# A change to a kernel

A Trainium2 kernel in raw Bass for eight cores. Each change is traced through the code before it is run; then its result is given, and at the end why.

## The inputs

From the reference program:

~~~python
D_MODEL = 1024
BATCH = 32
SEQ = 256
DEPTH = 2
DEC_BATCH = 8
DEC_SEQ = 1024
PAST_LEN = 256
GRID_W = 64
N_LRU_LAYERS = (DEPTH + 1) // 2
N_CM_LAYERS = DEPTH // 2
LRU_WIDTH = D_MODEL
LRU_HEADS = 16
LRU_HEAD_DIM = LRU_WIDTH // LRU_HEADS
CONV_WIDTH = 4
LRU_C = 8.0
CHUNK = 128
CM_WIDTH = D_MODEL
CM_GROUPS = 8
CM_GROUP_DIM = CM_WIDTH // CM_GROUPS
D_FF = int(math.ceil(8 * D_MODEL / 3 / 256) * 256)
N_MOD = 6
EPS = 1e-6
kernel_name = "hybrid_rglru_chunkmlp_diffusion_step"
def setup_inputs(seed: int = 0) -> dict:
    key = jax.random.key(seed)
    ks = iter(jax.random.split(key, 40))
    def nrm(shape, scale):
        return jax.random.normal(next(ks), shape, jnp.float32) * scale
    def gain(shape):
        return 1.0 + nrm(shape, 0.05)
    D, W, F = D_MODEL, LRU_WIDTH, D_FF
    u = jax.random.uniform(next(ks), (N_LRU_LAYERS, 2, W), jnp.float32, 0.9, 0.999)
    s = u ** (1.0 / LRU_C)
    lam = jnp.log(s) - jnp.log1p(-s)
    return {
        "x_prompt": nrm((BATCH, SEQ, D), 1.0),
        "x_sample": nrm((DEC_BATCH, DEC_SEQ, D), 1.0),
        "state_lru": nrm((DEC_BATCH, N_LRU_LAYERS, 2, W), 1.0),
        "c": nrm((DEC_BATCH, D), 1.0),
        "c_ctx": nrm((D,), 1.0),
        "mod_w": nrm((DEPTH, D, N_MOD * D), 0.5 * D ** -0.5),
        "mod_b": nrm((DEPTH, N_MOD * D), 0.02),
        "norm_mix": gain((DEPTH, D)),
        "norm_ffn": gain((DEPTH, D)),
        "lru_w_in": nrm((N_LRU_LAYERS, D, 2 * W), D ** -0.5),
        "lru_conv_w": nrm((N_LRU_LAYERS, CONV_WIDTH, W), CONV_WIDTH ** -0.5),
        "lru_conv_b": nrm((N_LRU_LAYERS, W), 0.02),
        "lru_ga_w": nrm((N_LRU_LAYERS, 2, LRU_HEADS, LRU_HEAD_DIM, LRU_HEAD_DIM), LRU_HEAD_DIM ** -0.5),
        "lru_ga_b": nrm((N_LRU_LAYERS, 2, W), 0.02),
        "lru_gx_w": nrm((N_LRU_LAYERS, 2, LRU_HEADS, LRU_HEAD_DIM, LRU_HEAD_DIM), LRU_HEAD_DIM ** -0.5),
        "lru_gx_b": nrm((N_LRU_LAYERS, 2, W), 0.02),
        "lru_lambda": lam,
        "lru_w_out": nrm((N_LRU_LAYERS, W, D), W ** -0.5),
        "cm_w_in": nrm((N_CM_LAYERS, D, 2 * CM_WIDTH), D ** -0.5),
        "cm_b_in": nrm((N_CM_LAYERS, 2 * CM_WIDTH), 0.02),
        "cm_ln_g": gain((N_CM_LAYERS, CM_WIDTH)),
        "cm_ln_b": nrm((N_CM_LAYERS, CM_WIDTH), 0.02),
        "cm_w_s": nrm((N_CM_LAYERS, CM_GROUPS, CHUNK, CHUNK), CHUNK ** -0.5),
        "cm_b_s": gain((N_CM_LAYERS, CM_GROUPS, CHUNK)),
        "cm_w_out": nrm((N_CM_LAYERS, CM_WIDTH, D), CM_WIDTH ** -0.5),
        "ffn_w_gate": nrm((DEPTH, D, F), D ** -0.5),
        "ffn_w_up": nrm((DEPTH, D, F), D ** -0.5),
        "ffn_w_down": nrm((DEPTH, F, D), F ** -0.5),
        "final_norm": gain((D,)),
    }
~~~

## The kernel

This version passes the check below. Parts that the changes do not touch are left out, as marked.

~~~python
import numpy as np
import concourse.bass as bass
import concourse.mybir as mybir
from concourse.bass_utils import run_bass_kernel_spmd
from contextlib import ExitStack
F32 = mybir.dt.float32
BF16 = mybir.dt.bfloat16
AF = mybir.ActivationFunctionType
ALU = mybir.AluOpType
NCORES = 8
D = 1024
KC = 8
T = 2048
TT = 512
HT = 1024
FF = 2816
# ... lines 17 to 24 left out
def R_GAB(z, c=0): return 176 + z * 8 + c
def R_GXB(z, c=0): return 192 + z * 8 + c
def R_LAM(z, c=0): return 208 + z * 8 + c
def R_BINU(c=0): return 224 + c
def R_LNG(c=0): return 232 + c
# ... lines 30 to 36 stand in the diff
    def __init__(self):
        self.w = None
        self.r = []
class _H:
    def __init__(self, call):
        self.call = call
    def then_inc(self, sem, n):
        self.call.append((sem, n))
# ... lines 45 to 52 left out
    def activation(self, *a, **k):
        return self._rec("activation", a, k)
# ... lines 55 to 60 left out
    def dma_start(self, *a, **k):
        return self._rec("dma_start", a, k)
    def matmul(self, *a, **k):
        return self._rec("matmul", a, k)
# ... lines 65 to 68 left out
    def tensor_copy(self, *a, **k):
        return self._rec("tensor_copy", a, k)
# ... lines 71 to 76 left out
    def transpose(self, *a, **k):
        return self._rec("transpose", a, k)
# ... lines 79 to 108 left out
class Prog:
    def __init__(self):
        self.tasks = []
        self.prio = 1
    def _add(self, eng, fns, rd, wr, extra, dur, prio, func=None, nbytes=0, dsem=None):
# ... lines 114 to 116 left out
        t.dur, t.func, t.nbytes, t.dsem = dur, func, nbytes, dsem
# ... lines 118 to 140 left out
    def op(self, eng, fn, rd=(), wr=(), extra=(), dur=0.7, prio=None, func=None):
        return self._add(eng, [fn], rd, wr, extra, dur, prio, func)
    def group(self, fns, rd=(), wr=(), extra=(), n=512, prio=None, dur=None):
        if dur is None:
            dur = len(fns) * (n / 2.4 + 2.5) / 1000.0
        return self._add("pe", fns, rd, wr, extra, dur, prio)
    def dma(self, eng, dsem, fn, rd=(), wr=(), extra=(), nbytes=0, prio=None):
        return self._add(eng, [fn], rd, wr, extra, 0.9 if eng == "pool" else 0.1, prio, None, nbytes, dsem)
# ... lines 149 to 201 left out
        order.sort(key=lambda t: (t.start, t.seq))
        return order
    def emit(self, order, sems, dsems):
        q = {e: [] for e in ("pe", "act", "dve", "pool", "sp")}
        count = {e: 0 for e in q}
        dcount = {n: 0 for n in dsems}
        known = {e: {} for e in q}
        for t in order:
# ... lines 210 to 212 left out
            for d in t.deps:
                if e == "pe" and d.eng == "pe" and d.dsem is None:
                    continue
                key, val = d.tok
# ... lines 217 to 219 left out
            for key, (val, d) in items:
                if kn.get(key, 0) >= val:
                    continue
                sem = sems[key] if key in sems else dsems[key]
                q[e].append([["wait_ge", (sem, val), {}]])
# ... lines 225 to 229 left out
            if t.dsem is not None:
                dcount[t.dsem] += 16
                t.tok = (t.dsem, dcount[t.dsem])
                t.last.then_inc(dsems[t.dsem], 16)
# ... lines 234 to 240 left out
def snapshot(ress):
    out = set()
    for r in ress:
        if r.w is not None:
            out.add(r.w)
        out.update(r.r)
    return list(out)
class Ring:
    def __init__(self, P, slots):
        self.P, self.slots, self.k = P, slots, 0
    def load(self, fn, nbytes, prio=None):
        name, tile, res = self.slots[self.k % len(self.slots)]
# ... lines 253 to 256 left out
class Banks:
    def __init__(self, ids):
        self.ids, self.i = ids, 0
    def __call__(self):
        b = self.ids[self.i % len(self.ids)]
        self.i += 1
        return b
def emit_program(P, A):
    x_fm, h, FS, MS, reg = A["x_fm"], A["h"], A["FS"], A["MS"], A["reg"]
    rstd, tmpn, tff, pcol, dcol = A["rstd"], A["tmpn"], A["tff"], A["pcol"], A["dcol"]
    pb = A["pb"]
    banks = [pb[:, i, :] for i in range(8)]
    identF, onesB = A["identF"], A["onesB"]
    XR = {(m, tt): Res() for m in range(KC) for tt in range(4)}
    HR = {(m, tt): Res() for m in range(KC) for tt in range(4)}
    FSR = {(j, tl): Res() for j in range(8) for tl in range(2)}
    MSR = {(m, tl): Res() for m in range(KC) for tl in range(2)}
    BANK = [Res() for _ in range(8)]
    RSTD = [Res(), Res()]
    TMPN = [Res(), Res()]
    TFF = [Res() for _ in range(4)]
    CONST = Res()
# ... lines 279 to 281 left out
    ringM = Ring(P, slotsM)
    ringG = Ring(P, ringF.slots + [("rg%d" % i, MS[:, 2 * i:2 * i + 2, :].rearrange("p a b -> p (a b)"), Res()) for i in range(4)])
    ringP = Ring(P, slotsM + [("rt%d" % i, tff[:, i, :].bitcast(BF16), TFF[i]) for i in (1, 2, 3)])
    rot = {"n": 0, "t": 0, "s": 0}
    def nxt(key, n):
        i = rot[key] % n
        rot[key] += 1
        return i
    def tsl(tt):
        return slice(tt * TT, (tt + 1) * TT)
    def col(r, n=1):
        return pcol[:, r:r + n]
    P.prio = 0
    P.op("pool", lambda e: e.memset(identF[:], 0.0), wr=[CONST], dur=0.3)
    P.op("pool", lambda e: e.affine_select(out=identF[:], in_=identF[:], compare_op=ALU.not_equal, fill=1.0,
                                           base=0, pattern=[[-1, 128]], channel_multiplier=1), wr=[CONST], dur=0.3)
    P.op("pool", lambda e: e.memset(onesB[:], 1.0), wr=[CONST], dur=0.3)
    P.op("pool", lambda e: e.memset(A["mhalf"][:, 0:1], -0.5), wr=[CONST], dur=0.2)
    P.op("pool", lambda e: e.memset(A["mhalf"][:, 1:2], EPS), wr=[CONST], dur=0.2)
    P.op("pool", lambda e: e.memset(A["onesrowF"][:], 1.0), wr=[CONST], dur=0.2)
# ... lines 302 to 314 stand in the diff
    P.op("act", lambda e: e.activation(out=dcol[:, SPT:SPT + 16], in_=col(R_LAM(0), 16), func=AF.Exp, scale=-1.0),
         rd=[CONST], wr=[CONST], dur=0.3)
    P.op("act", lambda e: e.activation(out=dcol[:, SPT:SPT + 16], in_=dcol[:, SPT:SPT + 16], func=AF.Ln, bias=1.0),
         rd=[CONST], wr=[CONST], dur=0.3)
    P.op("dve", lambda e: e.tensor_scalar(out=dcol[:, NSP4:NSP4 + 16], in0=dcol[:, SPT:SPT + 16], scalar1=-4.0, scalar2=None,
                                          op0=ALU.mult), rd=[CONST], wr=[CONST], dur=0.2)
    P.op("dve", lambda e: e.tensor_scalar(out=dcol[:, HGA:HGA + 32], in0=col(R_GAB(0), 32), scalar1=0.5, scalar2=None,
                                          op0=ALU.mult), rd=[CONST], wr=[CONST], dur=0.2)
    P.op("dve", lambda e: e.tensor_scalar(out=dcol[:, H0X2:H0X2 + 16], in0=col(R_ST(0), 16), scalar1=2.0, scalar2=None,
                                          op0=ALU.mult), rd=[CONST], wr=[CONST], dur=0.2)
    P.prio = 1
    modT, amod = A["modT"], A["amod"]
    def mod_piece(l, G, kc, prio=None, ring=ringF):
        def desc(slot):
            return slot, A["d_modw"][l, kc * 128:(kc + 1) * 128, G * 2048:(G + 1) * 2048]
        wv, wres = ring.load(desc, 1 << 20, prio=prio)
# ... lines 331 to 336 stand in the diff
        ti = 0
        tv = tff[:, ti, :]
        P.op("dve", lambda e: e.tensor_copy(out=tv, in_=banks[7][:]), rd=[BANK[7]], wr=[TFF[ti]], prio=0)
        P.group([(lambda e, q=q: e.transpose(out=banks[7][:, q * 128:(q + 1) * 128], in_=tv[:, q * 128:(q + 1) * 128],
                                             identity=identF[:])) for q in range(4)], rd=[TFF[ti], CONST], wr=[BANK[7]], prio=0)
# ... lines 342 to 347 left out
        if G == 0:
            for g in range(2):
                P.op("dve", lambda e: e.scalar_tensor_tensor(out=amod[:, l, 0, :, g], in0=modT[:, l, 8:16, g], scalar=1.0,
                                                             in1=col(R_NMIX(l), 8), op0=ALU.add, op1=ALU.mult),
                     rd=[CONST], wr=[MODR[l][G]], dur=0.2, prio=0)
        if G == 2:
            for g in range(2):
                P.op("dve", lambda e: e.scalar_tensor_tensor(out=amod[:, l, 1, :, g], in0=modT[:, l, 32:40, g], scalar=1.0,
                                                             in1=col(R_NFFN(l), 8), op0=ALU.add, op1=ALU.mult),
# ... lines 357 to 385 stand in the diff
                 rd=[XR[(m, tt)] for m in range(2 * q, 2 * q + 2)], wr=[HR[(m, tt)] for m in range(2 * q, 2 * q + 2)], dur=1.04)
        b = gb()
        P.group([(lambda e, kc=kc: e.matmul(banks[b], lhsT=onesB[:], rhs=h[:, kc, tsl(tt)], start=(kc == 0),
                                            stop=(kc == KC - 1))) for kc in range(KC)],
                rd=[HR[(m, tt)] for m in range(KC)] + [CONST], wr=[BANK[b]])
        u = tt % 2
        P.op("act", lambda e: e.activation(out=rstd[:, u, :], in_=banks[b], func=AF.Ln, bias=epsc, scale=1.0 / D),
             rd=[BANK[b], CONST], wr=[RSTD[u]], func="ln")
        P.op("act", lambda e: e.activation(out=rstd[:, u, :], in_=rstd[:, u, :], func=AF.Exp, scale=-0.5), wr=[RSTD[u]], func="exp")
# ... lines 395 to 397 left out
    def norm_apply(l, kind, tt):
# ... lines 399 to 401 left out
        for kc in range(KC):
            ti = nxt("n", 2)
            tv = tmpn[:, ti, :]
            P.op("dve", lambda e: e.scalar_tensor_tensor(
                out=tv, in0=x_fm[:, kc, tsl(tt)], scalar=amod[:, l, kind, kc, g:g + 1], in1=rstd[:, u, :],
                op0=ALU.mult, op1=ALU.mult), rd=[XR[(kc, tt)], RSTD[u], MODR[l][G2]], wr=[TMPN[ti]], dur=0.75)
            P.op("act", lambda e: e.activation(
                out=h[:, kc, tsl(tt)], in_=tv, func=AF.Identity, bias=modT[:, l, jsh * 8 + kc, g:g + 1], scale=1.0),
                rd=[TMPN[ti], MODR[l][G1]], wr=[HR[(kc, tt)]], dur=0.72)
    def resid(l, jgate, m, tt, b, prio=None):
        g = tt // 2
        P.op("dve", lambda e: e.scalar_tensor_tensor(out=x_fm[:, m, tsl(tt)], in0=banks[b], scalar=modT[:, l, jgate * 8 + m, g:g + 1],
                                                     in1=x_fm[:, m, tsl(tt)], op0=ALU.mult, op1=ALU.add),
# ... lines 415 to 422 stand in the diff
        for m in range(KC):
            wv, wres = w128(key, m * 128)
            for tl in range(2):
                b = gb()
                P.group([(lambda e, kc=kc: e.matmul(banks[b], lhsT=wv[:, kc, :], rhs=MS[:, kc, tsl(tl)],
                                                    start=(kc == 0), stop=(kc == KC - 1))) for kc in range(KC)],
                        rd=[wres] + [MSR[(kc, tl)] for kc in range(KC)], wr=[BANK[b]])
                resid(l, 2, m, 2 * hf + tl, b)
    def out_proj_tl(l, key, hf, gb):
# ... lines 432 to 446 stand in the diff
    BF = Banks([0, 1, 2, 3])
    BM = Banks([4, 5, 6])
    def ffn(l, hf, extra=(), mods=(), after=None):
        mods = list(mods)
        first = [True]
        tts = (2 * hf, 2 * hf + 1)
        for (j0, j1) in FGROUPS:
            nj = j1 - j0
            for jp in range(j0, j1, 2):
# ... lines 456 to 463 stand in the diff
                    jj = jp + mm - j0
                    for tl, tt in enumerate(tts):
                        bs = []
                        for wv, wres in w:
                            b = BF()
                            bs.append(b)
                            P.group([(lambda e, kc=kc: e.matmul(banks[b], lhsT=wv[:, kc, mm * 128:(mm + 1) * 128],
                                                                rhs=h[:, kc, tsl(tt)], start=(kc == 0), stop=(kc == KC - 1)))
# ... lines 472 to 476 left out
                        P.op("dve", lambda e: e.scalar_tensor_tensor(out=tv, in0=tv, scalar=1.0, in1=banks[bs[0]],
                                                                     op0=ALU.add, op1=ALU.mult),
                             rd=[BANK[bs[0]]], wr=[TFF[ti]], dur=0.75, prio=1)
                        P.op("dve", lambda e: e.tensor_tensor(out=FS[:, jj, tsl(tl)], in0=tv, in1=banks[bs[1]], op=ALU.mult),
                             rd=[BANK[bs[1]], TFF[ti]], wr=[FSR[(jj, tl)]], extra=extra, dur=0.7, prio=1)
                if mods:
                    mod_piece(*mods.pop(0), prio=2)
            last = after is not None and j1 == 22
# ... lines 485 to 492 stand in the diff
                for mm in range(2):
                    for tl in tls:
                        b = BF()
                        P.group([(lambda e, jj=jj: e.matmul(banks[b], lhsT=wv[:, jj, mm * 128:(mm + 1) * 128],
                                                            rhs=FS[:, jj, tsl(tl)], start=(jj == 0), stop=(jj == nj - 1)))
                                 for jj in range(nj)], rd=[wres] + [FSR[(jj, tl)] for jj in range(nj)], wr=[BANK[b]], prio=5)
                        resid(l, 5, pi * 2 + mm, 2 * hf + tl, b, prio=1)
# ... lines 500 to 513 left out
    xcb = reg[:, o:o + 512].bitcast(BF16); o += 512
    T1 = [reg[:, o:o + 1024], reg[:, o + 1024:o + 2048]]; o += 2048
    T2 = [reg[:, o:o + 1024], reg[:, o + 1024:o + 2048]]; o += 2048
    T3 = [reg[:, o:o + 1024], reg[:, o + 1024:o + 2048]]; o += 2048
    dcv = reg[:, o:o + 512].bitcast(BF16).rearrange("p (u k n) -> p u k n", u=2, k=4); o += 512
    xc = reg[:, o:o + 1024]; o += 1024
# ... lines 520 to 537 left out
    class LRes:
        def __init__(self):
            self.xr, self.xc, self.xcb = Res(), Res(), Res()
            self.T1, self.T2, self.T3 = [Res(), Res()], [Res(), Res()], [Res(), Res()]
        def all(self):
            return [self.xr, self.xc, self.xcb] + self.T1 + self.T2 + self.T3
    LR = [LRes() for _ in range(3)]
    DCV, GWR = [Res(), Res()], [Res(), Res()]
# ... lines 546 to 552 stand in the diff
        else:
            sets = [(LSet(0, 1024), [LR[0], LR[1]])]
        for S, rs in sets:
            P.op("pool", lambda e: e.memset(S.xr, 0.0), wr=[r.xr for r in rs], extra=extra, dur=1.0)
        k = 0
        for c in range(KC):
            u = c % 2
            wx, wxres = w128("d_lru_w_in", c * 128, ring)
# ... lines 561 to 574 left out
            for un in ([0], [1]) if hf == 0 else ([0, 1],):
                S, rs = sets[k % len(sets)]
# ... lines 577 to 579 left out
                rxr, rxc, rxcb = [r.xr for r in rs], [r.xc for r in rs], [r.xcb for r in rs]
                r1, r2, r3 = ([[r.T1[z] for r in rs] for z in range(2)], [[r.T2[z] for r in rs] for z in range(2)],
# ... lines 582 to 594 left out
                for i, tl in enumerate(un):
                    b = gbf()
                    if hf == 0:
                        rk = lambda kk: xs3[:, :, kk:kk + 256]
                        ov = banks[b].rearrange("p (s w) -> p s w", w=256)
                    else:
                        rk = lambda kk: S.xr[:, i * TT + kk:i * TT + kk + TT]
                        ov = banks[b]
# ... lines 603 to 610 stand in the diff
                            b = gbg()
                            isl = slice(i * TT, (i + 1) * TT)
                            P.group([lambda e: e.matmul(banks[b], lhsT=gw[:, u, idx, :], rhs=S.xcb[:, isl], start=True, stop=True)],
# ... lines 614 to 624 stand in the diff
                for z in range(2):
                    P.op("act", lambda e: e.activation(out=S.T2[z], in_=S.T2[z], func=AF.Sqrt, bias=1.0, scale=-1.0),
                         wr=r2[z], dur=0.15 + 0.45 * w, func="sqrt")
                    P.op("dve", lambda e: e.tensor_tensor(out=S.T3[z], in0=S.T3[z], in1=S.T2[z], op=ALU.mult), rd=r2[z],
                         wr=r3[z], dur=0.1 + 0.56 * w)
                    if hf == 0:
                        a4 = S.T1[z].rearrange("p (s w) -> p s w", w=256)
                        P.op("dve", lambda e: e.memset(a4[:, :, 0 if z == 0 else 255], 0.0), wr=r1[z], dur=0.1)
# ... lines 633 to 637 left out
                    P.op("dve", lambda e: e.tensor_tensor_scan(out=dirn(S.T2[z]), data0=dirn(S.T1[z]), data1=dirn(S.T3[z]),
                                                               initial=ini, op0=ALU.mult, op1=ALU.add),
                         rd=r1[z] + r3[z] + [CONST], wr=r2[z], dur=0.1 + 1.12 * w)
                    if hf == 0:
                        h4 = S.T2[z].rearrange("p (s w) -> p s w", w=256)
                        P.op("pool", lambda e: e.tensor_scalar(out=stfm[:, c, 2 * un[0]:2 * un[0] + 2, z], in0=h4[:, :, 255 if z == 0 else 0],
# ... lines 644 to 668 stand in the diff
    VG, VTM = [[Res(), Res()], [Res(), Res()]], [Res(), Res()]
    CRES = WVR + [CCR, WSTR, BINR] + VG[0] + VG[1] + VTM
    cmx = {}
    def cm_setup(gb):
        ex = snapshot(LRES)
        cmx["ex"] = ex
        lnb_row = vg[0][0:1, :]
        bs_row = vg[1][0:1, :].rearrange("p (g n) -> p g n", n=128)
        rs_row = tmpn[0:1, :, :].rearrange("p a b -> p (a b)").rearrange("p (g n) -> p g n", n=128)
# ... lines 678 to 695 stand in the diff
                                              rhs=wsT[:, q * 4 + g, :], start=True, stop=True)) for g in range(4)],
                    rd=[WSTR, CONST], wr=[BANK[b]], n=128)
            P.op("dve", lambda e: e.tensor_copy(out=rs_row[:, q * 4:q * 4 + 4, :], in_=banks[b][0:1, :].rearrange("p (g n) -> p g n", n=128)),
                 rd=[BANK[b]], wr=TMPN)
        for q in range(2):
            b = gb()
            fns = []
# ... lines 703 to 713 left out
    def cm(hf, gb):
# ... lines 715 to 724 left out
        for j in range(8):
            u = j % 2
            tl = j // 4
            tt = 2 * hf + tl
            jsl = slice(hf * HT + j * 128, hf * HT + (j + 1) * 128)
            lsl = slice(j * 128, (j + 1) * 128)
            st = stats[:, u, :]
            for q in range(2):
                b = gb()
                fns = [(lambda e, kc=kc: e.matmul(banks[b], lhsT=h[:, kc, jsl], rhs=wvt[:, kc, q * 512:(q + 1) * 512],
# ... lines 735 to 741 stand in the diff
                     rd=[VG[u][q]], wr=[STAT[u]])
            P.op("dve", lambda e: e.bn_aggr(out=st[:, 12:14], in_=st[:, 0:12]), wr=[STAT[u]], dur=0.21)
            P.op("dve", lambda e: e.tensor_scalar(out=st[:, 14:15], in0=st[:, 13:14], scalar1=EPS, scalar2=None, op0=ALU.add),
                 wr=[STAT[u]], dur=0.16)
            P.op("pool", lambda e: e.tensor_tensor(out=st[:, 15:16], in0=st[:, 14:15], in1=A["mhalf"][:, 0:1], op=ALU.pow),
                 rd=[CONST], wr=[STAT[u]], dur=0.55)
            P.op("dve", lambda e: e.tensor_scalar(out=vtm[u], in0=vg[u], scalar1=st[:, 12:13], scalar2=st[:, 15:16],
                                                  op0=ALU.subtract, op1=ALU.mult), rd=[STAT[u]] + VG[u], wr=[VTM[u]], dur=0.81)
            for q in range(2):
                b = gb()
                P.group([(lambda e, g4=g4: e.matmul(banks[b][:, g4 * 128:(g4 + 1) * 128],
                                                    lhsT=vtm[u][:, (q * 4 + g4) * 128:(q * 4 + g4 + 1) * 128],
                                                    rhs=wsT[:, q * 4 + g4, :], start=True, stop=True))
                         for g4 in range(4)], rd=[VTM[u], WSTR], wr=[BANK[b]], n=160)
                tv = vg[u][:, q * 512:(q + 1) * 512].rearrange("p (g n) -> p g n", n=128)
                gfv = col(R_LNG(4 * q), 4).unsqueeze(2).to_broadcast([128, 4, 128])
                P.op("dve", lambda e: e.tensor_tensor(out=tv, in0=banks[b].rearrange("p (g n) -> p g n", n=128), in1=gfv, op=ALU.mult),
                     rd=[BANK[b], CONST], wr=[VG[u][q]])
            tv = vg[u].rearrange("p (g n) -> p g n", n=128)
            P.op("dve", lambda e: e.tensor_tensor(out=tv, in0=tv, in1=Cc[:], op=ALU.add), rd=[CCR], wr=VG[u], dur=1.22)
# ... lines 762 to 810 stand in the diff
            mod_piece(0, G, kc, prio=2)
    out_proj_tl(0, "d_lru_w_out", 0, BM)
    for tt in (0, 1):
# ... lines 814 to 824 stand in the diff
    cm_setup(BM)
    ffn(0, 0, extra=fsA, mods=[(1, 0, kc) for kc in range(KC)])
    ffn(0, 1, mods=[(1, G, kc) for G in (1, 2) for kc in range(KC)])
    for tt in (0, 1):
        norm_tile(1, 0, tt, BM)
    cm(0, BM)
    for tt in (0, 1):
        norm_tile(1, 1, tt, BM)
    for tt in (2, 3):
        norm_tile(1, 0, tt, BM)
    cm(1, BM)
    for tt in (2, 3):
# ... lines 837 to 848 stand in the diff
_INFO = {}
def build_nc():
    nc = bass.Bass("TRN2", target_bir_lowering=False)
# ... lines 852 to 874 stand in the diff
        A["x_fm"] = sb("x_fm", [128, KC, T], F32)
        A["h"] = sb("h", [128, KC, T], BF16)
        A["FS"] = sb("FS", [128, 8, HT], BF16)
        A["MS"] = sb("MS", [128, KC, HT], BF16)
        A["ringF"] = sb("ringF", [128, 4, 2048], BF16)
        A["ringM"] = sb("ringM", [128, 3, 1024], BF16)
        A["nreg"] = 9232
        A["reg"] = sb("reg", [128, 9232], F32)
        A["rstd"] = sb("rstd", [128, 2, 512], F32)
        A["tmpn"] = sb("tmpn", [128, 2, 512], F32)
        A["tff"] = sb("tff", [128, 4, 512], F32)
        A["pcol"] = sb("pcol", [128, NCOLS], F32)
        A["identF"] = sb("identF", [128, 128], F32)
# ... lines 888 to 894 left out
        A["stfm"] = sb("stfm", [128, KC, 4, 2], F32)
# ... lines 896 to 898 left out
        sems, dsems = {}, {}
        for n in ["pe", "act", "dve", "pool"]:
            sems[n] = es.enter_context(nc.semaphore("s_" + n))
        for n in DNAMES:
            dsems[n] = es.enter_context(nc.semaphore("d_" + n))
        P = Prog()
        outs = emit_program(P, A)
        order = P.schedule()
        _INFO["order"] = order
        q = P.emit(order, sems, dsems)
        for t in outs:
            key, val = t.tok
            q["sp"].append([["wait_ge", (dsems[key], val), {}]])
        block = es.enter_context(nc.Block())
        @block.tensor
        def _(e):
            for calls in q["pe"]:
                replay(calls, e)
        @block.scalar
        def _(e):
            for calls in q["act"]:
                replay(calls, e)
        @block.vector
        def _(e):
# ... lines 923 to 925 left out
        def _(e):
            for calls in q["pool"]:
                replay(calls, e)
        @block.sync
        def _(e):
            for calls in q["sp"]:
                replay(calls, e)
# ... lines 933 to 952 stand in the diff
    for c in range(8):
        for idx in range(4):
            src = ga if idx < 2 else gx
            z = idx % 2
            for two in range(2):
                gwh[c // 4, two * 64:(two + 1) * 64, c % 4, idx, two * 64:(two + 1) * 64] = src[z, 2 * c + two]
    shared["gwh"] = gwh.reshape(2, 128, 2048)
    def rows(v):
        return f(v).reshape(-1, 128)
    common_rows = [rows(inp["mod_b"]), rows(inp["norm_mix"]), rows(inp["norm_ffn"]), rows(inp["final_norm"]),
                   rows(inp["lru_conv_w"][0]), rows(inp["lru_conv_b"][0]), rows(inp["lru_ga_b"][0]), rows(inp["lru_gx_b"][0]),
# ... lines 964 to 975 stand in the diff
def kernel(**inputs):
    in_maps = _prep_inputs(inputs)
    if "nc" not in _NC_CACHE:
        _NC_CACHE["nc"] = build_nc()
    nc = _NC_CACHE["nc"]
    res = run_bass_kernel_spmd(nc, in_maps, core_ids=list(range(NCORES)))
    y_prompt = np.zeros((32, 256, D), np.float32)
# ... lines 983 to 991 stand in the diff
~~~

## The check

Each version is built for the chip and then run in the instruction-level simulator with its race detector on. The run must end, and the outputs must be finite and agree with the reference within bounds. A version can fail by a data race, a semaphore race, a deadlock, NaN or inf, wrong values, a read of memory that it has not written, or a refusal by the build. The simulator fills memory that was never written with NaN and refuses most reads of bytes that still belong to an earlier tile.

## Change 1, to the kernel above

~~~diff
--- before.py
+++ after.py
@@ -30,7 +30,6 @@
 def R_ST(z, c=0): return 240 + z * 8 + c
 def R_C(c=0): return 256 + c
 def R_CCTX(c=0): return 264 + c
-NROWS = 384
 NCOLS = 272
 class Res:
     __slots__ = ("w", "r")
@@ -302,13 +301,7 @@
     condT = A["condT"]
     P.op("pool", lambda e: e.memset(condT[:], 0.0), wr=[CONST], dur=0.3)
     epsc = A["mhalf"][:, 1:2]
-    PT = Res()
-    ptst = reg[:, 0:384].rearrange("p (g f) -> p g f", f=128)
-    P.dma("sp", "setup", lambda e: e.dma_start(out=ptst, in_=A["d_ptab"].rearrange("(g p) f -> p g f", p=128)), wr=[PT], nbytes=196608)
-    bk = banks[7]
-    P.group([(lambda e, g=g: e.transpose(out=bk[:, g * 128:(g + 1) * 128], in_=ptst[:, g, :], identity=identF[:]))
-             for g in range(3)], rd=[PT, CONST], wr=[BANK[7]], n=512)
-    P.op("dve", lambda e: e.tensor_copy(out=pcol[:], in_=bk[:, 0:NCOLS]), rd=[BANK[7]], wr=[CONST])
+    P.dma("sp", "setup", lambda e: e.dma_start(out=pcol[:], in_=A["d_ptab"]), wr=[CONST], nbytes=139264)
     NSP4, HGA, HGX, H0X2, SPT = 0, 16, 32, 48, 64
     P.op("act", lambda e: e.activation(out=condT[:, :, 0], in_=col(R_CCTX(), 8), func=AF.Silu), rd=[CONST], wr=[CONST], dur=0.3)
     P.op("act", lambda e: e.activation(out=condT[:, :, 1], in_=col(R_C(), 8), func=AF.Silu), rd=[CONST], wr=[CONST], dur=0.3)
@@ -331,6 +324,8 @@
         P.group([(lambda e, blk=blk: e.matmul(banks[7][32 * blk:32 * blk + 32, :], lhsT=condT[:, kc, :],
                                               rhs=wv[:, blk * 512:(blk + 1) * 512], start=(kc == 0), stop=(kc == KC - 1)))
                  for blk in range(4)], rd=[wres, CONST], wr=[BANK[7]], dur=0.6, prio=0)
+        if kc == 5:
+            P.lastmm = P.tasks[-1]
         if kc == KC - 1:
             mod_final(l, G)
     def mod_final(l, G):
@@ -357,29 +352,9 @@
                      rd=[CONST], wr=[MODR[l][G]], dur=0.2, prio=0)
             P.op("dve", lambda e: e.tensor_scalar(out=modT[:, l, 40:48, :], in0=modT[:, l, 40:48, :], scalar1=0.5, scalar2=None,
                                                   op0=ALU.mult), wr=[MODR[l][G]], dur=0.2, prio=0)
-    xstgA = [FS[:, 2 * i:2 * i + 2, :].rearrange("p a b -> p (a b)").bitcast(F32) for i in range(4)]
-    xstgB = [reg[:, 1032 + 1024 * i:1032 + 1024 * (i + 1)] for i in range(4)]
-    XSTG = [[Res() for _ in range(4)] for _ in range(2)]
-    def load_x(hf, gb, j0, j1, extra=()):
-        for j in range(j0, j1):
-            s = nxt("s", 4)
-            xt = (xstgA, xstgB)[hf][s]
-            P.dma("sp", "xs%d" % s, lambda e: e.dma_start(out=xt, in_=A["d_xin"][j * 128:(j + 1) * 128, :]), wr=[XSTG[hf][s]],
-                  nbytes=524288, extra=extra)
-            for hb in range(2):
-                b = gb()
-                P.group([(lambda e, q=q: e.transpose(out=banks[b][:, q * 128:(q + 1) * 128],
-                                                     in_=xt[:, (hb * 4 + q) * 128:(hb * 4 + q + 1) * 128],
-                                                     identity=identF[:])) for q in range(4)],
-                        rd=[XSTG[hf][s], CONST], wr=[BANK[b]], dur=0.7)
-                tt = j // 4
-                dst = x_fm[:, hb * 4:hb * 4 + 4, j * 128:(j + 1) * 128]
-                src = banks[b].rearrange("p (a b) -> p a b", b=128)
-                wr = [XR[(m, tt)] for m in range(hb * 4, hb * 4 + 4)]
-                if hb == 0 or hf == 1:
-                    P.op("dve", lambda e: e.tensor_copy(out=dst, in_=src), rd=[BANK[b]], wr=wr)
-                else:
-                    P.op("act", lambda e: e.activation(out=dst, in_=src, func=AF.Copy), rd=[BANK[b]], wr=wr, dur=0.6)
+    def load_x(tt, extra=()):
+        P.dma("sp", "xs%d" % tt, lambda e: e.dma_start(out=x_fm[:, :, tsl(tt)], in_=A["d_xin"][tt]),
+              wr=[XR[(m, tt)] for m in range(KC)], extra=extra, nbytes=2 << 20)
     def norm_stats(tt, gb):
         for q in range(4):
             P.op("act", lambda e: e.activation(out=h[:, 2 * q:2 * q + 2, tsl(tt)], in_=x_fm[:, 2 * q:2 * q + 2, tsl(tt)], func=AF.Square),
@@ -415,8 +390,7 @@
              rd=[BANK[b], MODR[l][1 if jgate == 2 else 2]], wr=[XR[(m, tt)]], dur=0.75, prio=prio)
     def w128(key, c0, ring=ringM):
         def desc(slot):
-            return (slot.rearrange("p (kc n) -> p kc n", n=128),
-                    A[key][:, c0:c0 + 128].rearrange("(kc p) n -> p kc n", p=128))
+            return slot, A[key][c0 // 128]
         wv, wres = ring.load(desc, 1 << 19)
         return wv.rearrange("p (kc n) -> p kc n", n=128), wres
     def out_proj(l, key, hf, gb):
@@ -432,15 +406,14 @@
         ws = []
         for p in range(4):
             def desc(slot):
-                return (slot.rearrange("p (kc n) -> p kc n", n=256),
-                        A[key][:, p * 256:(p + 1) * 256].rearrange("(kc p) n -> p kc n", p=128))
+                return (slot.rearrange("p (m n) -> p m n", m=2), A[key][2 * p:2 * p + 2].rearrange("m p n -> p m n"))
             wv, wres = ringF.load(desc, 1 << 20)
-            ws.append((wv.rearrange("p (kc n) -> p kc n", n=256), wres))
+            ws.append((wv.rearrange("p (m kc n) -> p m kc n", m=2, n=128), wres))
         for tl in range(2):
             for m in range(KC):
                 wv, wres = ws[m // 2]
                 b = gb()
-                P.group([(lambda e, kc=kc: e.matmul(banks[b], lhsT=wv[:, kc, m % 2 * 128:(m % 2 + 1) * 128], rhs=MS[:, kc, tsl(tl)],
+                P.group([(lambda e, kc=kc: e.matmul(banks[b], lhsT=wv[:, m % 2, kc, :], rhs=MS[:, kc, tsl(tl)],
                                                     start=(kc == 0), stop=(kc == KC - 1))) for kc in range(KC)],
                         rd=[wres] + [MSR[(kc, tl)] for kc in range(KC)], wr=[BANK[b]])
                 resid(l, 2, m, 2 * hf + tl, b)
@@ -456,8 +429,7 @@
                 w = []
                 for key in ("d_ffn_g", "d_ffn_u"):
                     def desc(slot, key=key):
-                        return (slot.rearrange("p (kc n) -> p kc n", n=256),
-                                A[key][l, :, jp * 128:(jp + 2) * 128].rearrange("(kc p) n -> p kc n", p=128))
+                        return slot, A[key][l, jp // 2]
                     wv, wres = ringF.load(desc, 1 << 20, prio=2)
                     w.append((wv.rearrange("p (kc n) -> p kc n", n=256), wres))
                 for mm in range(2):
@@ -485,8 +457,7 @@
             pcs = []
             def dload(pi):
                 def desc(slot):
-                    return (slot[:, 0:nj * 256].rearrange("p (jj n) -> p jj n", n=256),
-                            A["d_ffn_d"][l][j0 * 128:j1 * 128, pi * 256:(pi + 1) * 256].rearrange("(jj p) n -> p jj n", p=128))
+                    return slot[:, 0:nj * 256], A["d_ffn_d"][l, pi][:, j0 * 256:j1 * 256]
                 wv, wres = ringF.load(desc, nj * 256 * 512, prio=2)
                 return wv[:, 0:nj * 256].rearrange("p (jj n) -> p jj n", n=256), wres
             def down(pi, tls, wv, wres):
@@ -546,7 +517,7 @@
     LRES = LR[0].all() + LR[1].all() + DCV + GWR
     stfm = A["stfm"]
     STR = Res()
-    hold_ms, hold_fs = [], []
+    hold_ms = []
     def lru(hf, gbf, gbg, gby, ring, extra=()):
         if hf == 0:
             sets = [(LSet(0, 512), [LR[0]]), (LSet(512, 512), [LR[1]]), (LSet(0, 0, FSF), [LR[2]])]
@@ -603,8 +574,8 @@
                     P.group([(lambda e, kk=kk: e.matmul(ov, lhsT=dcv[:, u, kk, :], rhs=rk(kk), start=(kk == 0), stop=(kk == 3)))
                              for kk in range(4)], rd=rxr + [DCV[u]], wr=[BANK[b]])
                     P.op("dve", lambda e: e.tensor_scalar(out=S.xc[:, i * TT:(i + 1) * TT], in0=banks[b], scalar1=col(R_CONVB(c)),
-                                                          scalar2=None, op0=ALU.add), rd=[BANK[b], CONST], wr=[rxc[i]], extra=hold_fs, dur=0.74)
-                P.op("act", lambda e: e.activation(out=S.xcb, in_=S.xc, func=AF.Copy), rd=rxc, wr=rxcb, extra=hold_fs, dur=0.15 + 0.45 * w)
+                                                          scalar2=None, op0=ALU.add), rd=[BANK[b], CONST], wr=[rxc[i]], dur=0.74)
+                P.op("dve", lambda e: e.tensor_copy(out=S.xcb, in_=S.xc), rd=rxc, wr=rxcb, dur=0.07 + 0.27 * w)
                 for z in range(2):
                     for (idx, dst, dstR, bc) in ((z, S.T1[z], r1[z], HGA), (2 + z, S.T3[z], r3[z], HGX)):
                         for i, tl in enumerate(un):
@@ -614,11 +585,11 @@
                                     rd=[GWR[u], rxcb[i]], wr=[BANK[b]])
                             P.op("act", lambda e: e.activation(out=dst[:, isl], in_=banks[b], func=AF.Tanh,
                                                                bias=dcol[:, bc + z * 8 + c:bc + z * 8 + c + 1], scale=0.5),
-                                 rd=[BANK[b], CONST], wr=[dstR[i]], extra=hold_fs, func="tanh")
+                                 rd=[BANK[b], CONST], wr=[dstR[i]], func="tanh")
                     nsp = dcol[:, NSP4 + z * 8 + c:NSP4 + z * 8 + c + 1]
                     P.op("act", lambda e: e.activation(out=S.T1[z], in_=S.T1[z], func=AF.Exp, bias=nsp, scale=nsp),
                          rd=[CONST], wr=r1[z], dur=0.35 + 0.45 * w, func="exp")
-                    P.op("act", lambda e: e.activation(out=S.T2[z], in_=S.T1[z], func=AF.Square), rd=r1[z], wr=r2[z], extra=hold_fs,
+                    P.op("act", lambda e: e.activation(out=S.T2[z], in_=S.T1[z], func=AF.Square), rd=r1[z], wr=r2[z],
                          dur=0.15 + 0.45 * w)
                     P.op("dve", lambda e: e.scalar_tensor_tensor(out=S.T3[z], in0=S.T3[z], scalar=1.0, in1=S.xc, op0=ALU.add,
                                                                  op1=ALU.mult), rd=rxc, wr=r3[z], dur=0.1 + 0.56 * w)
@@ -644,25 +615,21 @@
                                                                scalar1=0.5, scalar2=None, op0=ALU.mult), rd=r2[z], wr=[STR], dur=1.1)
                 P.op("dve", lambda e: e.tensor_tensor(out=S.T3[0], in0=S.T2[0], in1=S.T2[1], op=ALU.add),
                      rd=r2[0] + r2[1], wr=r3[0], dur=0.1 + 0.56 * w)
+                if hf == 0 and c == 3:
+                    A["_hold"] = [P.tasks[-1]]
                 P.op("dve", lambda e: e.scalar_tensor_tensor(out=MS[:, c, us], in0=S.T3[0], scalar=0.5, in1=MS[:, c, us],
                                                              op0=ALU.mult, op1=ALU.mult), rd=r3[0], wr=[MSR[(c, i)] for i in un],
                      dur=0.1 + 0.56 * w)
         if hf == 0:
-            strow = tmpn.rearrange("p a b -> p (a b)")[0:8, :]
-            for q in range(2):
-                b = gbg()
-                P.group([(lambda e, c4=c4: e.transpose(out=banks[b][0:8, c4 * 128:(c4 + 1) * 128],
-                                                       in_=stfm[:, q * 4 + c4, :, :].rearrange("p s z -> p (s z)"),
-                                                       identity=identF[:])) for c4 in range(4)], rd=[STR, CONST], wr=[BANK[b]], dur=0.8)
-                P.op("dve", lambda e: e.tensor_copy(out=strow[:, q * 512:(q + 1) * 512], in_=banks[b][0:8, :]), rd=[BANK[b]], wr=TMPN)
-            A["_st"] = P.dma("sp", "stout", lambda e: e.dma_start(out=A["d_stout"][:, :], in_=strow), rd=TMPN, nbytes=32768)
+            A["_st"] = P.dma("sp", "stout", lambda e: e.dma_start(out=A["d_stout"], in_=stfm[:].rearrange("p c s z -> p (c s z)")),
+                             rd=[STR], nbytes=32768)
     o = 0
     wvt = reg[:, o:o + 4096].bitcast(BF16).rearrange("p (kc n) -> p kc n", n=1024); o += 4096
     Cc = reg[:, o:o + 1024].rearrange("p (g n) -> p g n", n=128); o += 1024
     wsT = reg[:, o:o + 512].bitcast(BF16).rearrange("p (g n) -> p g n", n=128); o += 512
     vg = [reg[:, o:o + 1024], reg[:, o + 1024:o + 2048]]; o += 2048
     vtm = [reg[:, o:o + 512].bitcast(BF16), reg[:, o + 512:o + 1024].bitcast(BF16)]
-    wsn = reg[:, o:o + 1024].rearrange("p (g n) -> p g n", n=128); o += 1024
+    o += 1024
     binv = reg[0:1, o:o + 512].bitcast(BF16); o += 512
     assert o <= A["nreg"]
     WVR, CCR, WSTR, BINR = [Res() for _ in range(4)], Res(), Res(), Res()
@@ -678,18 +645,11 @@
         P.dma("pool", "binv", lambda e: e.dma_start(out=binv, in_=A["d_cm_b_in"][None, 1024:2048]), wr=[BINR], extra=ex, nbytes=4096)
         for q in range(4):
             P.dma("pool", "wv%d" % q, lambda e: e.dma_start(
-                out=wvt[:, :, q * 256:(q + 1) * 256],
-                in_=A["d_cm_w_in"][:, 1024 + q * 256:1024 + (q + 1) * 256].rearrange("(kc p) n -> p kc n", p=128)),
+                out=wvt[:, 2 * q:2 * q + 2, :], in_=A["d_cm_w_v"][:, 2 * q:2 * q + 2, :]),
                 wr=[WVR[q]], extra=ex, nbytes=1 << 20)
-        P.dma("sp", "su0", lambda e: e.dma_start(out=wsn, in_=A["d_cm_w_s"].rearrange("g p q -> p g q")), wr=VTM, extra=ex, nbytes=524288)
+        P.dma("pool", "su0", lambda e: e.dma_start(out=wsT[:], in_=A["d_cm_w_s"]), wr=[WSTR], extra=ex, nbytes=524288)
         P.dma("sp", "su1", lambda e: e.dma_start(out=lnb_row, in_=A["d_cm_ln_b"][None, :]), wr=VG[0], extra=ex, nbytes=4096)
         P.dma("sp", "su2", lambda e: e.dma_start(out=bs_row, in_=A["d_cm_b_s"][None, :, :]), wr=VG[1], extra=ex, nbytes=4096)
-        for q in range(2):
-            b = gb()
-            P.group([(lambda e, g=g: e.transpose(out=banks[b][:, g * 128:(g + 1) * 128], in_=wsn[:, q * 4 + g, :],
-                                                 identity=identF[:])) for g in range(4)], rd=VTM + [CONST], wr=[BANK[b]], dur=0.8)
-            P.op("dve", lambda e: e.tensor_copy(out=wsT[:, q * 4:q * 4 + 4, :], in_=banks[b].rearrange("p (g n) -> p g n", n=128)),
-                 rd=[BANK[b]], wr=[WSTR], extra=ex)
         for q in range(2):
             b = gb()
             P.group([(lambda e, g=g: e.matmul(banks[b][0:1, g * 128:(g + 1) * 128], lhsT=onesB[:, 0:1],
@@ -735,7 +695,7 @@
                                                   start=(kc == 0), stop=False)) for kc in range(KC)]
                 fns.append(lambda e: e.matmul(banks[b], lhsT=onesB[0:1, :], rhs=binv[:, q * 512:(q + 1) * 512],
                                               start=False, stop=True))
-                P.group(fns, rd=[HR[(kc, tt)] for kc in range(KC)] + [WVR[2 * q], WVR[2 * q + 1], BINR, CONST], wr=[BANK[b]])
+                P.group(fns, rd=[HR[(kc, tt)] for kc in range(KC)] + WVR + [BINR, CONST], wr=[BANK[b]])
                 P.op("act", lambda e: e.activation(out=vg[u][:, q * 512:(q + 1) * 512], in_=banks[b], func=AF.Gelu_apprx_tanh),
                      rd=[BANK[b]], wr=[VG[u][q]], dur=0.6, func="gelu")
                 P.op("dve", lambda e: e.bn_stats(out=st[:, q * 6:(q + 1) * 6], in_=vg[u][:, q * 512:(q + 1) * 512]),
@@ -762,49 +722,32 @@
             P.op("dve", lambda e: e.tensor_tensor(out=MS[:, :, lsl], in0=tv, in1=MS[:, :, lsl], op=ALU.mult),
                  rd=VG[u], wr=[MSR[(m, tl)] for m in range(KC)], dur=1.22)
         out_proj(1, "d_cm_w_out", hf, gb)
-    ystg = [reg[:, i * 1024:(i + 1) * 1024] for i in range(2)]
-    YSTG = [[Res(), Res()], [Res(), Res()]]
     youts = []
-    def final_tile(tt, gb, extra):
+    def final_tile(tt, gb):
         norm_stats(tt, gb)
         u = tt % 2
         for kc in range(KC):
             P.op("dve", lambda e: e.scalar_tensor_tensor(out=x_fm[:, kc, tsl(tt)], in0=x_fm[:, kc, tsl(tt)],
                                                          scalar=col(R_FN(kc)), in1=rstd[:, u, :], op0=ALU.mult,
                                                          op1=ALU.mult), rd=[RSTD[u], CONST], wr=[XR[(kc, tt)]], dur=0.75)
-        for j in range(tt * 4, tt * 4 + 4):
-            s_ = j % 2
-            for hb in range(2):
-                b = gb()
-                P.group([(lambda e, q=q: e.transpose(out=banks[b][:, q * 128:(q + 1) * 128],
-                                                     in_=x_fm[:, hb * 4 + q, j * 128:(j + 1) * 128], identity=identF[:]))
-                         for q in range(4)], rd=[XR[(m, tt)] for m in range(hb * 4, hb * 4 + 4)] + [CONST], wr=[BANK[b]], dur=0.8)
-                dst = ystg[s_][:, hb * 512:(hb + 1) * 512]
-                if hb == 0:
-                    P.op("dve", lambda e: e.tensor_copy(out=dst, in_=banks[b]), rd=[BANK[b]], wr=[YSTG[s_][hb]], extra=extra)
-                else:
-                    P.op("act", lambda e: e.activation(out=dst, in_=banks[b], func=AF.Copy), rd=[BANK[b]], wr=[YSTG[s_][hb]],
-                         extra=extra, dur=0.6)
-            youts.append(P.dma("sp", "ys%d" % s_, lambda e: e.dma_start(out=A["d_yout"][j * 128:(j + 1) * 128, :], in_=ystg[s_]),
-                               rd=YSTG[s_], nbytes=524288))
+            if kc % 2 == 1:
+                youts.append(P.dma("sp", "ys%d" % (tt % 2), lambda e: e.dma_start(
+                    out=A["d_yout"][tt][:, kc - 1:kc + 1, :], in_=x_fm[:, kc - 1:kc + 1, tsl(tt)]),
+                    rd=[XR[(kc - 1, tt)], XR[(kc, tt)]], nbytes=524288))
     B0 = Banks([0, 1, 2, 3, 4, 5, 6])
     P.prio = 0
-    load_x(0, B0, 0, 4)
+    load_x(0)
     norm_stats(0, B0)
     for kc in range(KC):
         mod_piece(0, 0, kc, prio=0, ring=ringG)
-    B1 = Banks([1])
-    load_x(0, B1, 4, 8)
-    norm_stats(1, B1)
+    load_x(1, extra=[P.lastmm])
+    norm_stats(1, B0)
     for tt in (0, 1):
         norm_apply(0, 0, tt)
     P.prio = 1
     hold_ms.extend(snapshot([sl[2] for sl in ringG.slots[4:]]))
-    hold_fs.extend(snapshot(XSTG[0]))
-    lru(0, Banks([2, 3]), Banks([4, 5, 6]), Banks([0]), ringP, extra=snapshot([PT]))
+    lru(0, Banks([2, 3]), Banks([1, 4, 5, 6]), Banks([0]), ringP)
     hold_ms.clear()
-    hold_fs.clear()
-    lruA = snapshot(LR[0].all() + LR[1].all() + [PT])
     fsA = snapshot(LR[2].all())
     for G in (1, 2):
         for kc in range(KC):
@@ -814,11 +757,12 @@
         norm_tile(0, 1, tt, BM)
     P.prio = 2
     BX = Banks([0, 1, 2])
-    load_x(1, BX, 8, 16, extra=lruA)
+    for tt in (2, 3):
+        load_x(tt, extra=A["_hold"])
     for tt in (2, 3):
         norm_tile(0, 0, tt, BX)
     P.prio = 1
-    lru(1, BM, BM, BM, ringM, extra=snapshot(XSTG[1]))
+    lru(1, BM, BM, BM, ringM)
     out_proj(0, "d_lru_w_out", 1, BM)
     for tt in (2, 3):
         norm_tile(0, 1, tt, BM)
@@ -837,12 +781,11 @@
         norm_tile(1, 1, tt, BM)
     ffn(1, 0)
     BZ = Banks([4, 5, 6, 7])
-    cx = snapshot(CRES)
     P.prio = 3
     for tt in (0, 1):
-        final_tile(tt, BZ, cx)
+        final_tile(tt, BZ)
     P.prio = 1
-    ffn(1, 1, after=lambda tt: final_tile(tt, BZ, cx))
+    ffn(1, 1, after=lambda tt: final_tile(tt, BZ))
     return youts + [A["_st"]]
 DNAMES = ["rf0", "rf1", "rf2", "rf3", "rm0", "rm1", "rm2", "setup", "xs0", "xs1", "xs2", "xs3", "rt1", "rt2", "rt3", "rg0", "rg1", "rg2", "rg3", "gw0", "gw1", "stout",
           "binv", "wv0", "wv1", "wv2", "wv3", "su0", "su1", "su2", "ys0", "ys1"]
@@ -852,23 +795,24 @@
     A = {}
     def din(name, shape):
         return nc.dram_tensor(name, shape, F32, kind="ExternalInput").ap()
-    A["d_xin"] = din("xin", [T, D])
-    A["d_ptab"] = din("ptab", [NROWS, 128])
+    A["d_xin"] = din("xin", [4, 128, KC, TT])
+    A["d_ptab"] = din("ptab", [128, NCOLS])
     A["d_modw"] = din("modw", [2, D, 6 * D])
-    A["d_lru_w_in"] = din("lru_w_in", [D, 2 * D])
+    A["d_lru_w_in"] = din("lru_w_in", [16, 128, D])
     A["d_gwh"] = din("gwh", [2, 128, 2048])
-    A["d_lru_w_out"] = din("lru_w_out", [D, D])
-    A["d_cm_w_in"] = din("cm_w_in", [D, 2 * D])
+    A["d_lru_w_out"] = din("lru_w_out", [8, 128, D])
+    A["d_cm_w_in"] = din("cm_w_in", [8, 128, D])
+    A["d_cm_w_v"] = din("cm_w_v", [128, KC, D])
     A["d_cm_b_in"] = din("cm_b_in", [2 * D])
     A["d_cm_ln_b"] = din("cm_ln_b", [D])
-    A["d_cm_w_s"] = din("cm_w_s", [8, 128, 128])
+    A["d_cm_w_s"] = din("cm_w_s", [128, 8, 128])
     A["d_cm_b_s"] = din("cm_b_s", [8, 128])
-    A["d_cm_w_out"] = din("cm_w_out", [D, D])
-    A["d_ffn_g"] = din("ffn_g", [2, D, FF])
-    A["d_ffn_u"] = din("ffn_u", [2, D, FF])
-    A["d_ffn_d"] = din("ffn_d", [2, FF, D])
-    A["d_yout"] = nc.dram_tensor("yout", [T, D], F32, kind="ExternalOutput").ap()
-    A["d_stout"] = nc.dram_tensor("stout", [8, D], F32, kind="ExternalOutput").ap()
+    A["d_cm_w_out"] = din("cm_w_out", [8, 128, D])
+    A["d_ffn_g"] = din("ffn_g", [2, 11, 128, 2048])
+    A["d_ffn_u"] = din("ffn_u", [2, 11, 128, 2048])
+    A["d_ffn_d"] = din("ffn_d", [2, 4, 128, 22 * 256])
+    A["d_yout"] = nc.dram_tensor("yout", [4, 128, KC, TT], F32, kind="ExternalOutput").ap()
+    A["d_stout"] = nc.dram_tensor("stout", [128, 64], F32, kind="ExternalOutput").ap()
     with ExitStack() as es:
         def sb(name, shape, dt):
             return es.enter_context(nc.sbuf_tensor(name, shape, dt))
@@ -933,20 +877,24 @@
     return nc
 def _prep_inputs(inp):
     f = lambda a: np.ascontiguousarray(np.asarray(a, dtype=np.float32))
+    def tiles(w):
+        w = f(w)
+        return f(w.reshape(8, 128, w.shape[1] // 128, 128).transpose(2, 1, 0, 3)).reshape(-1, 128, D)
     xp, xs = f(inp["x_prompt"]), f(inp["x_sample"])
     shared = {
         "modw": f(inp["mod_w"]),
-        "lru_w_in": f(inp["lru_w_in"][0]),
-        "lru_w_out": f(inp["lru_w_out"][0]),
-        "cm_w_in": f(inp["cm_w_in"][0]),
+        "lru_w_in": tiles(inp["lru_w_in"][0]),
+        "lru_w_out": tiles(inp["lru_w_out"][0]),
+        "cm_w_in": tiles(inp["cm_w_in"][0][:, :1024]),
+        "cm_w_v": f(f(inp["cm_w_in"][0])[:, 1024:].reshape(8, 128, D).transpose(1, 0, 2)),
         "cm_b_in": f(inp["cm_b_in"][0]),
         "cm_ln_b": f(inp["cm_ln_b"][0]),
-        "cm_w_s": f(inp["cm_w_s"][0]),
+        "cm_w_s": f(f(inp["cm_w_s"][0]).transpose(2, 0, 1)),
         "cm_b_s": f(inp["cm_b_s"][0]),
-        "cm_w_out": f(inp["cm_w_out"][0]),
-        "ffn_g": f(inp["ffn_w_gate"]),
-        "ffn_u": f(inp["ffn_w_up"]),
-        "ffn_d": f(inp["ffn_w_down"]),
+        "cm_w_out": tiles(inp["cm_w_out"][0]),
+        "ffn_g": f(f(inp["ffn_w_gate"]).reshape(2, 8, 128, 11, 256).transpose(0, 3, 2, 1, 4)).reshape(2, 11, 128, 2048),
+        "ffn_u": f(f(inp["ffn_w_up"]).reshape(2, 8, 128, 11, 256).transpose(0, 3, 2, 1, 4)).reshape(2, 11, 128, 2048),
+        "ffn_d": f(f(inp["ffn_w_down"]).reshape(2, 22, 128, 4, 256).transpose(0, 3, 2, 1, 4)).reshape(2, 4, 128, 22 * 256),
     }
     ga, gx = f(inp["lru_ga_w"][0]), f(inp["lru_gx_w"][0])
     gwh = np.zeros((2, 128, 4, 4, 128), np.float32)
@@ -964,12 +912,11 @@
                    rows(inp["lru_lambda"][0]), rows(inp["cm_b_in"][0][:1024]), rows(inp["cm_ln_g"][0])]
     in_maps = []
     for i in range(NCORES):
-        tab = np.zeros((NROWS, 128), np.float32)
         r = np.concatenate(common_rows + [rows(inp["state_lru"][i, 0]), rows(inp["c"][i]), rows(inp["c_ctx"])], axis=0)
-        tab[:r.shape[0]] = r
         m = dict(shared)
-        m["xin"] = np.ascontiguousarray(np.concatenate([xp[4 * i:4 * i + 4].reshape(1024, D), xs[i]], axis=0))
-        m["ptab"] = tab
+        x = np.concatenate([xp[4 * i:4 * i + 4].reshape(1024, D), xs[i]], axis=0)
+        m["xin"] = f(x.reshape(4, TT, KC, 128).transpose(0, 3, 2, 1))
+        m["ptab"] = f(r.T)
         in_maps.append(m)
     return in_maps
 _NC_CACHE = {}
@@ -983,9 +930,9 @@
     y_sample = np.zeros((8, 1024, D), np.float32)
     new_state = np.zeros((32, 1, 2, D), np.float32)
     for i in range(NCORES):
-        y = np.asarray(res.results[i]["yout"], dtype=np.float32)
+        y = np.asarray(res.results[i]["yout"], dtype=np.float32).reshape(4, 128, KC, TT).transpose(0, 3, 2, 1).reshape(T, D)
         y_prompt[4 * i:4 * i + 4] = y[:1024].reshape(4, 256, D)
         y_sample[i] = y[1024:]
-        st = np.asarray(res.results[i]["stout"], dtype=np.float32)
-        new_state[4 * i:4 * i + 4, 0] = st.reshape(4, 2, D)
+        st = np.asarray(res.results[i]["stout"], dtype=np.float32).reshape(128, KC, 4, 2)
+        new_state[4 * i:4 * i + 4, 0] = st.transpose(2, 3, 1, 0).reshape(4, 2, D)
     return (y_prompt, y_sample, new_state)
~~~

### Trace

1. Hunks in order.
 - `NROWS` goes.
 - Parameter table: `ptst`, three transposes and the bank 7 copy become one DMA into `pcol` on `setup`.
 - `mod_piece`: `P.lastmm` recorded at `kc == 5`.
 - `load_x`: staging in FS and `reg` goes; one DMA per tt into `x_fm` on `xs0`..`xs3`.
 - `w128`, `out_proj_tl`, ffn gate/up/down: sources pre-tiled.
 - lru: `hold_fs` goes, `xcb` is cast on dve, `A["_hold"]` is recorded, state goes out straight from `stfm`.
 - cm: `wsn` and its transposes go; `wsT` and `wvt` are loaded directly; the matmul reads all of `WVR`.
 - `final_tile`: `ystg` and transposes go; four DMAs per tt from `x_fm` on `ys0`/`ys1`.
 - Driver: extras dropped, banks changed.
 - DRAM shapes, host packing and unpacking.

2. Table. Rows of `r`: 96+16+16+8 = 136, conv 32+8 = 176, gates 16+16 = 208, lambda 224, BINU 232, LNG 240, state 256, c 264, c_ctx 272. That equals `NCOLS`, and `f(r.T)` is [128, 272], matching `pcol[:]`. The DMA has `wr=[CONST]`, and the `Silu`, `Exp` and dve readers name CONST. Host row x becomes column x, as the old transpose made it.

3. x load. `x.reshape(4, TT, KC, 128).transpose(0, 3, 2, 1)` is [tt, p, kc, t]; the destination `x_fm[:, :, tsl(tt)]` is [128, 8, 512] F32, so no cast is asked of the sp queue. Each of tt 0..3 uses its own semaphore once. Is every reader ordered? `norm_stats` and `norm_apply` name `XR[(m, tt)]`, and the DMA writes all eight m. `P.lastmm` is set during the first `mod_piece` loop, before `load_x(1, extra=[P.lastmm])`; `A["_hold"]` is set at c = 3 of `lru(0, ...)`, before tt 2 and 3. Neither name is read early.

4. Does dropping the staging holds expose FS or `reg`? The old `hold_fs` guarded FS against `xstgA`, and the extras guarded `reg` against `ptst` and `xstgB`. None of those buffers remains. The lru sets still share LR[0], LR[1] between halves, and `fsA` still goes to `ffn(0, 0, extra=fsA, ...)`. Banks remain under `BANK`; adding bank 1 to `gbg` therefore brings waits on its last user. This closes.

5. Weight layouts. `tiles` gives [C, p, kc, n], flattened to [C, 128, 1024]. For `lru_w_in` C = 16, and `c0 // 128` for c = 0 and 7 reads tiles 0 and 7. In `out_proj_tl` the slot is (m, kc, n) = 2·8·128 = 2048; m = 5 takes `ws[2]`, entry 1, tile 5. Right.
 Gate/up: [l, 11, p, kc, 256] at `jp // 2`; jp = 0, 2, ..., 20 gives 0..10. FGROUPS is not printed, but the loop consumes pairs and ends at 22. Down: [l, pi, p, 22, 256] sliced `j0 * 256:j1 * 256` fills nj·256 columns. The sizes agree. The cast to bf16 inside `Ring.load` stands in left-out lines and its issuing queue is unchanged by the diff.

6. cm. Host `transpose(2, 0, 1)` turns w[g, p, q] into [q, g, p], the same as the removed per-group transposes. The DMA casts F32 to BF16 and is issued from `pool`, which the Trainium skill's DMA page requires for a cast. `wr=[WSTR]` and `extra=ex` cover it. `wvt[:, 2q:2q+2, :]` is now split by kc, so each matmul group needs all four pieces; `+ WVR +` names them.
 The removed `wsn` load was also the write carrying `ex` onto `VTM`. Does `vtm` now overwrite live lru data? Its dve write reads `VG[u]`, written by Gelu from a bank written by matmuls that read `WVR`; those DMAs carry `extra=ex`. The chain of semaphore waits orders it after the lru users.

7. State output. `stfm` holds c 0..7, s 0..3 and z 0..1 = 64 columns, all written with `wr=[STR]`; the DMA has `rd=[STR]`. `transpose(2, 3, 1, 0)` restores (s, z, c, p). TMPN loses one user and needs no replacement. The dve `tensor_copy` into `xcb` names `rxc` and `rxcb`; F32 to BF16 in SBUF is legal.

8. `final_tile` data. Each pair DMA reads `x_fm[:, kc-1:kc+1, tsl(tt)]` after the two dve writes, through `rd=[XR[(kc - 1, tt)], XR[(kc, tt)]]`. No later instruction writes those tiles. Host unpacking [tt, p, kc, t] to [tt, t, kc, p] is right. Values are sound.

9. `final_tile` semaphores. For tt = 0, kc = 1, 3, 5, 7 each issue a DMA on `ys0`; `dcount[t.dsem] += 16` gives tokens 16, 32, 48, 64. tt = 2 adds 80, 96, 112, 128. `ys1` does the same for tt = 1 and 3.
 Is there anything between two DMAs of one tt? The second waits on the dve ops for kc = 2 and 3. Those read RSTD and CONST and write XR tiles of their own; none waits on `ys0`. So the first DMA may be in flight when the second is issued.
 In the removed code the order existed: output j+2 on `ys0` needed `ystg[s_]` refilled, and that write had `wr=[YSTG[s_][hb]]`, a WAR on the earlier DMA. Its token had to be met first, so one DMA was in flight per semaphore. The removal of the stage takes that wait away.

10. Who waits on the partial values? `build_nc` has `for t in outs: key, val = t.tok` and appends `wait_ge` for every entry of `youts`, without dropping lower values. The sp stream ends with `ys0 >= 16`, 32, 48, 64, then the `ys1` values, then `ys0 >= 80` and on.
 Can `ys0 >= 16` be met by different increments? Eight DMAs on `ys0` add to it, and the second, with its 16 engines, may post before the first has finished. The Trainium skill's DMA page says completion is not FIFO per issuing engine, and that two DMAs in flight sharing one semaphore let a wait for the earlier pass early; it asks for one semaphore per in-flight slot. Issue in order on sp therefore does not decide it.

11. Could that be harmless or ordered elsewhere? The last wait, `ys0 >= 128`, needs all eight, so data is complete at the end and the values would be correct. The intermediate waits are still ambiguous. Lines 114 to 140 of `_add` are left out; the printed dependencies show no chain between DMAs of one semaphore. `xs0`..`xs3`, `setup`, `stout`, `su0` and `wv0`..`wv3` each have one increment, so the ambiguity is confined to `ys0` and `ys1`.

12. Weighing. Layouts, shapes, ordering of buffers and operands close, and no deadlock, NaN or build refusal appears. The one open fault is step 9 with step 10: several unordered DMA increments on one output semaphore and waits on intermediate values. Every schedule contains those waits. The forecast is that the detector reports a semaphore race on `ys0` or `ys1`; the remaining chance of a pass is that completions on one queue count as ordered, or that the unseen part of `_add` chains them.

Verdict before the run: it fails with a semaphore race (chance of passing: 35 in 100).

### Result

The version failed with a semaphore race.

~~~text
SemaphoreRace: SP (I-12691) waits for semaphore $134 d_ys0 >= 16, which can be met by SP (I-12660) (incremented it to 16) and also by SP (I-12682) (incremented it to 128): on hardware the wait may pass after either.
~~~

## Trying a fix

Steps 9 and 10 found this fault. I-12660 is the `ys0` DMA whose token is 16, I-12682 the one whose token is 128, and the wait `d_ys0 >= 16` comes from the loop over `outs`. One wait per semaphore, at its largest token, counts every increment.

~~~diff
--- before.py
+++ after.py
@@ -851,6 +851,9 @@
         _INFO["order"] = order
         q = P.emit(order, sems, dsems)
+        final = {}
         for t in outs:
             key, val = t.tok
+            final[key] = max(final.get(key, 0), val)
+        for key, val in final.items():
             q["sp"].append([["wait_ge", (dsems[key], val), {}]])
         block = es.enter_context(nc.Block())
~~~

SP should now end with `ys0 >= 128`, `ys1 >= 128` and `stout >= 16`. Each counts every increment its semaphore receives, so none is left uncounted. No printed instruction rewrites an `x_fm` tile after its output DMA, so no partial wait on `ys0` or `ys1` should arise in `emit`. The same loop cures `ys1`. The remaining risk is a second fault, in a layout or in left-out lines, that this message hid. Chance of passing: 89 in 100.

The patched version passed the check.

The pass confirms that waiting once per semaphore at the largest token clears the message on `ys0`, and that no second fault showed behind it; it does not test `ys1` alone, and nothing ran on a chip. The patch cures the ambiguity: the partial waits are gone, and no wait for an earlier DMA is added. What SP guarantees at its end is unchanged. It gives up no overlap and no part of the change.

## Why change 1 failed

The rule that decides the case is that, for DMAs in flight on one semaphore, an increment which a wait did not count must be ordered after the wait, or after the increments that the wait counted. Increments of different DMAs have no such order by themselves, because a DMA's packets may be spread over several engines.

The passing kernel had the same loop over `outs`. There each DMA read `ystg[s_]`, whose refill had `wr=[YSTG[s_][hb]]`, so each `ys` DMA had completed before the next on that semaphore was issued.

A chip would likely not be harmed (not run): nothing printed follows these waits on SP, and the old list also held a 128 wait for `ys0` and one for `ys1`, which together cover all of `yout`.

The trace in hindsight. The forecast was right. Step 10 decided it, with step 9 finding the lost WAR wait on `YSTG`. Step 11's "so the ambiguity is confined to `ys0` and `ys1`" does not follow from its reason: its list omits the ring semaphores and `gw0`, `gw1`, and `Ring.load` and other uses are partly left out. The patched version, which changes only the final waits and passes, bears the conclusion out. Step 9 guesses which tt holds which token, and the order of the waits given in step 10 rests on that guess; `emit` numbers them in schedule order, so only the set 16 to 128 is sure. The result settles both doubts of step 12: `_add` does not chain all the `ys0` DMAs, and completions on one queue do not count as ordered.

To carry over. When a change removes a staging buffer between compute and output DMAs, check whether its reuse was what kept one DMA in flight per semaphore; if so, a wait that leaves out a DMA that may still be in flight on that semaphore is safe only where that DMA's increment is ordered after the wait, or after the increments that the wait counts.
